# Normalised gated mixing and convolution block with a gated embedding branch

A Trainium2 kernel in raw Bass, and a series of changes to it. Each change is traced through the code, then its result is given.

The kernel walks the sequence in blocks of 512 rows, and each block runs 46 weight units (`V`, `T`, `O`, `P`, `G`) on the tensor engine into six rotating `acc` banks. The sync engine streams weights, `x` and `p` in, while the scalar and vector engines (with gpsimd for the low part of the first two units) split the operands into a high and a low float32r part, so that three matmuls give one product. Scalar and vector work is laid out in slots 4 to 49, where slot `s` splits unit `s + 1` and, up to slot 46, consumes the product of unit `s - 1`. Semaphore counts computed from the block and unit number order the engines, among them `quarters`, `w_lo_ready`, `rstd_ready`, `x2_ready` and `squares_done`. While block `b` runs, the `x` tiles of block `b + 1` are loaded into `x_in`, squared, normalised and transposed.

## The inputs

The reference program's inputs, by name, type and shape:

~~~text
x: float32 [1, 2048, 1024]
p: float32 [1, 1, 2048, 256]
norm_g: float32 [1, 1024]
w_in: float32 [1, 1024, 3584]
ln_v_g: float32 [1, 512]
ln_v_b: float32 [1, 512]
w_s: float32 [1, 4, 128, 128]
b_s: float32 [1, 4, 128]
conv_w: float32 [1, 512, 3]
w_out: float32 [1, 1024, 1024]
ple_norm_g: float32 [1, 1024]
w_ple_gate: float32 [1, 1024, 1024]
w_ple_proj: float32 [1, 256, 1024]
final_g: float32 [1024]
~~~

## The kernel

This version passes the check below.

~~~python
from contextlib import ExitStack
import concourse.bass as bass
from concourse import mybir
P = 128
HALF = 512
F32 = mybir.dt.float32
F32R = mybir.dt.float32r
I32 = mybir.dt.int32
BF16 = mybir.dt.bfloat16
ALU = mybir.AluOpType
ACT = mybir.ActivationFunctionType
EPS = 1e-6
RSQRT_MAGIC = 0x5F3759DF
NEWTON_ROUNDS = 3
V0, T0, O0, G0, UNITS = 0, 4, 28, 36, 46
Q = 4 * UNITS
PARTS = ("z_a", "u", "h", "gate_c", "gate_b", "z_b")
O_CHUNKS = ((4, 5), (6, 7), (0, 1), (2, 3))
def unit_kind(u):
    if u < T0:
        return "V", 0, u
    if u < O0:
        return "T", (u - T0) // 6, (u - T0) % 6
    if u < G0:
        return "O", (u - O0) // 4, (u - O0) % 4
    half, part = divmod(u - G0, 5)
    return ("P", half, 0) if part == 0 else ("G", half, part - 1)
READERS = (["act"] * 4 + ["dve", "dve", "act", "dve", "dve", "dve"] * 4 + ["dve"] * 8 + ["act"] * 16)
ACC_BANKS = 6
ACT_READS = READERS.count("act")
DVE_READS = READERS.count("dve")
def acc_index(u, tile):
    kind, a, part = unit_kind(u)
    if kind == "V":
        return tile
    if kind == "T":
        return u
    if kind == "O":
        return 28 + 4 * a + tile
    return 36 + 8 * a + (4 if kind == "G" else 0) + tile
def reads_through(n):
    return READERS[:n + 1].count(READERS[n])
JOBS_AFTER = {
    27: [("mix", 0, 0), ("mix", 1, 0)],
    28: [("mix", 2, 0), ("mix", 3, 0)],
    29: [("xt", 0, 0), ("xt", 0, 1)],
    30: [("pt", 0, 0), ("pt", 1, 0)],
    31: [("xt", 1, 0), ("xt", 1, 1)],
    32: [("x1t", 0, 0), ("x1t", 1, 0)],
    33: [("x1t", 2, 0), ("x1t", 3, 0)],
    36: [("x1t", 0, 1), ("x1t", 1, 1)],
    37: [("x1t", 2, 1), ("x1t", 3, 1)],
    41: [("xt", 2, 0), ("xt", 2, 1)],
    42: [("xt", 3, 0), ("xt", 3, 1)],
}
JOBS = sum(len(v) for v in JOBS_AFTER.values())
PRO_JOBS = 10
def jobs_of(last):
    return [(u, job) for u in sorted(JOBS_AFTER) for job in JOBS_AFTER[u] if not (last and job[0] == "xt")]
def build(nc, x, p, norm_g, w_in, ln_v_g, ln_v_b, w_s, b_s, conv_w, w_out, ple_norm_g, w_ple_gate,
          w_ple_proj, final_g, out):
    _, seq, d = x.shape
    width = ln_v_g.shape[1]
    heads, chunk = b_s.shape[1], b_s.shape[2]
    ple = p.shape[3]
    KC = d // P
    TILES = HALF // P
    BLOCKS = seq // HALF
    KP = ple // P
    assert (KC, TILES, heads, chunk, width, KP) == (8, 4, 4, P, HALF, 2)
    COLUMN0 = {"u": 0, "v": width, "z_a": 2 * width, "h": 3 * width, "gate_b": 4 * width,
               "gate_c": 5 * width, "z_b": 6 * width}
    x_tiles = x[0].rearrange("(b i p) d -> b i p d", i=TILES, p=P)
    x_block = x[0].rearrange("(b i p) d -> b p i d", i=TILES, p=P)
    p_block = p[0, 0].rearrange("(b i p) c -> b p i c", i=TILES, p=P)
    out_tiles = out[0].rearrange("(b i p) d -> b i p d", i=TILES, p=P)
    w_in_k = w_in[0].rearrange("(k p) n -> p k n", p=P)
    w_out_k = w_out[0].rearrange("(k p) n -> p k n", p=P)
    w_gate_k = w_ple_gate[0].rearrange("(k p) n -> p k n", p=P)
    w_proj_k = w_ple_proj[0].rearrange("(k p) n -> p k n", p=P)
    with ExitStack() as ctx:
        def sb(name, shape, dt):
            return ctx.enter_context(nc.sbuf_tensor(name, shape, dt))
        def sem(name):
            return ctx.enter_context(nc.semaphore(name))
        hn_hi = sb("hn_hi", [P, KC, HALF], F32R)
        hn_lo = sb("hn_lo", [P, KC, HALF], F32R)
        mix_hi = sb("mix_hi", [P, KC, HALF], F32R)
        mix_lo = sb("mix_lo", [P, KC, HALF], F32R)
        x1_hi = sb("x1_hi", [P, KC, HALF], F32R)
        x1_lo = sb("x1_lo", [P, KC, HALF], F32R)
        pt_hi = sb("pt_hi", [P, KP, HALF], F32R)
        pt_lo = sb("pt_lo", [P, KP, HALF], F32R)
        wst_hi = sb("wst_hi", [P, heads, P], F32R)
        wst_lo = sb("wst_lo", [P, heads, P], F32R)
        w_hi = sb("w_hi", [P, 2, 2 * HALF], F32R)
        w_lo = sb("w_lo", [P, 2, 2 * HALF], F32R)
        ones_r = sb("ones_r", [P, P], F32R)
        w_raw = sb("w_raw", [P, 2, 2 * HALF], F32)
        x_in = sb("x_in", [P, 2, d], F32)
        x_res = sb("x_res", [P, TILES, d], F32)
        norm_b = sb("norm_b", [P, d], F32)
        final_b = sb("final_b", [P, d], F32)
        uz = sb("uz", [P, TILES, HALF], F32)
        v_raw = sb("v_raw", [P, TILES, HALF], F32)
        mix_add = sb("mix_add", [P, heads, P], F32)
        p_nat = sb("p_nat", [P, TILES, ple], F32)
        ident = sb("ident", [P, P], F32)
        xc = sb("xc", [P, HALF + 2], F32)
        xc_tail = sb("xc_tail", [P, heads, 2], F32)
        conv = sb("conv", [P, HALF], F32)
        h_copy = sb("h_copy", [P, HALF], F32)
        gate = sb("gate", [P, 2, HALF], F32)
        branch = sb("branch", [P, 2, HALF], F32)
        square = sb("square", [P, d], BF16)
        ln_g_c = sb("ln_g_c", [P, heads], F32)
        ln_b_c = sb("ln_b_c", [P, heads], F32)
        conv_c = sb("conv_c", [P, heads, 3], F32)
        ple_c = sb("ple_c", [P, KC], F32)
        bn = sb("bn", [P, TILES, 6], F32)
        mean_var = sb("mean_var", [P, TILES, 2], F32)
        sums = sb("sums", [P, 16], F32)
        var = sb("var", [P, 16], F32)
        shifted = sb("shifted", [P, 16], I32)
        rstd = sb("rstd", [P, 16], F32)
        newton = sb("newton", [P, 16], F32)
        warm = sb("warm", [P, 2], F32)
        C_V, C_X, C_X1, C_X2 = 0, 4, 8, 12
        acc = ctx.enter_context(nc.psum_tensor("acc", [P, ACC_BANKS, HALF], F32))
        small = ctx.enter_context(nc.psum_tensor("small", [P, 2, HALF], F32))
        w_landed = [sem("w_landed0"), sem("w_landed1")]
        x_first_landed = [sem(f"x_first_landed{i}") for i in range(TILES)]
        x_in_landed = [sem("x_in_landed0"), sem("x_in_landed1")]
        x_res_landed = sem("x_res_landed")
        p_landed = sem("p_landed")
        norm_landed = sem("norm_landed")
        const_landed = sem("const_landed")
        out_stored = sem("out_stored")
        quarters = sem("quarters")
        mix_done = sem("mix_done")
        xt_done = sem("xt_done")
        pt_done = sem("pt_done")
        x1t_done = sem("x1t_done")
        wst_done = sem("wst_done")
        w_hi_ready = sem("w_hi_ready")
        acc_read_act = sem("acc_read_act")
        sigmoid_ready = sem("sigmoid_ready")
        branch_hi_ready = sem("branch_hi_ready")
        v_hi_ready = sem("v_hi_ready")
        small_hi_ready = sem("small_hi_ready")
        squares_done = sem("squares_done")
        w_lo_ready = sem("w_lo_ready")
        acc_read_dve = sem("acc_read_dve")
        small_read = sem("small_read")
        v_norm_ready = sem("v_norm_ready")
        v_lo_ready = sem("v_lo_ready")
        branch_ready = sem("branch_ready")
        branch_lo_ready = sem("branch_lo_ready")
        xn_ready = sem("xn_ready")
        x2_ready = sem("x2_ready")
        y_ready = sem("y_ready")
        rstd_ready = sem("rstd_ready")
        vec_step = sem("vec_step")
        ident_ready = sem("ident_ready")
        masked = sem("masked")
        pool_set = sem("pool_set")
        VEC_PRO, VEC_BLOCK = 23, 92
        EVENTS_PRO, EVENTS = 2, 5
        block = ctx.enter_context(nc.Block())
        def w_source(u):
            kind, a, part = unit_kind(u % UNITS)
            if kind == "V":
                return w_in_k[:, 2 * part:2 * part + 2, COLUMN0["v"]:COLUMN0["v"] + HALF]
            if kind == "T":
                c = COLUMN0[PARTS[part]] + a * P
                return w_in_k[:, :, c:c + P]
            cols = slice(a * HALF, (a + 1) * HALF)
            if kind == "O":
                k = O_CHUNKS[part][0]
                return w_out_k[:, k:k + 2, cols]
            if kind == "P":
                return w_proj_k[:, :, cols]
            return w_gate_k[:, 2 * part:2 * part + 2, cols]
        def w_view(t, u):
            k = KC if unit_kind(u % UNITS)[0] == "T" else 2
            return t[:, u % 2, :].rearrange("p (k n) -> p k n", k=k)
        def quarter(b, u, tile=3):
            return b * Q + 4 * u + tile + 1
        def event(b, e):
            return b * EVENTS + EVENTS_PRO + e + 1
        def over_blocks(eng, body):
            with eng.Fori(0, BLOCKS - 1) as b:
                body(b, False)
            body(BLOCKS - 1, True)
        @block.sync
        def _(sp):
            def load_w(b, u):
                if not (isinstance(b, int) and b == 0 and u < 2):
                    sp.wait_ge(w_lo_ready, b * UNITS + u - 1)
                sp.dma_start(w_view(w_raw, u), w_source(u)).then_inc(w_landed[u % 2], 16)
            sp.sem_inc(out_stored, 16 * TILES)
            for i in range(TILES):
                sp.dma_start(x_res[:, i, :], x_tiles[0, i]).then_inc(x_first_landed[i], 16)
                if i == 1:
                    load_w(0, 0)
                    sp.dma_start(norm_b[:, :], norm_g[0:1, :].to_broadcast([P, d])).then_inc(norm_landed, 16)
            load_w(0, 1)
            sp.dma_start(uz[:, 0, :].rearrange("t (h s) -> t h s", h=heads),
                         w_s[0].rearrange("h t s -> t h s")).then_inc(const_landed, 16)
            sp.dma_start(uz[:, 1, :], b_s.rearrange("l h t -> l (h t)").to_broadcast([P, heads * P])).then_inc(const_landed, 16)
            load_w(0, 2)
            with nc.allow_non_contiguous_dma(reason="a few hundred parameters, once"):
                sp.dma_start(ln_g_c[:, :], ln_v_g[0].rearrange("(h p) -> p h", p=P)).then_inc(const_landed, 16)
                sp.dma_start(ln_b_c[:, :], ln_v_b[0].rearrange("(h p) -> p h", p=P)).then_inc(const_landed, 16)
                sp.dma_start(conv_c[:, :, :], conv_w[0].rearrange("(h p) k -> p h k", p=P)).then_inc(const_landed, 16)
                sp.dma_start(ple_c[:, :], ple_norm_g[0].rearrange("(k p) -> p k", p=P)).then_inc(const_landed, 16)
            load_w(0, 3)
            sp.dma_start(final_b[:, :], final_g.rearrange("(l n) -> l n", l=1).to_broadcast([P, d])).then_inc(const_landed, 16)
            for u in range(4, 8):
                load_w(0, u)
            def body(b, last):
                for u in range(8, UNITS if last else UNITS + 8):
                    load_w(b, u)
                    if u == 12:
                        sp.wait_ge(out_stored, (b + 1) * (16 * TILES))
                        sp.wait_ge(xt_done, b * 8 + 8)
                        sp.dma_start(x_res[:, :, :], x_block[b]).then_inc(x_res_landed, 16)
                        sp.dma_start(p_nat[:, :, :], p_block[b]).then_inc(p_landed, 16)
                    if u == 8 and not last:
                        for i in (0, 1):
                            sp.wait_ge(xt_done, b * 8 + 6 + 2 * i)
                            sp.dma_start(x_in[:, i, :], x_tiles[b + 1, i]).then_inc(x_in_landed[i], 16)
                    if u in (31, 33) and not last:
                        i = 2 if u == 31 else 3
                        sp.wait_ge(xt_done, b * 8 + 8 + 2 * (i - 1))
                        sp.dma_start(x_in[:, i % 2, :], x_tiles[b + 1, i]).then_inc(x_in_landed[i % 2], 16)
                for i in range(TILES):
                    sp.wait_ge(y_ready, b * TILES + i + 1)
                    sp.dma_start(out_tiles[b, i], x_res[:, i, :]).then_inc(out_stored, 16)
            over_blocks(sp, body)
            sp.wait_ge(out_stored, (BLOCKS + 1) * TILES * 16)
        @block.gpsimd
        def _(pool):
            pool.memset(warm[:, 0:1], 0.0).then_inc(pool_set, 1)
            pool.memset(ident[:, :], 0.0).then_inc(pool_set, 1)
            pool.memset(xc_tail[:, :, :], 0.0).then_inc(pool_set, 1)
            pool.wait_ge(pool_set, 3)
            pool.affine_select(out=ident[:, :], in_=ident[:, :], compare_op=ALU.not_equal, fill=1.0, base=0,
                               pattern=[[-1, P]], channel_multiplier=1).then_inc(ident_ready, 1)
            for u in (0, 1):
                pool.wait_ge(w_hi_ready, u + 1)
                pool.tensor_tensor(w_lo[:, u, :], w_raw[:, u, :], w_hi[:, u, :].bitcast(F32),
                                   ALU.subtract).then_inc(w_lo_ready, 1)
            pool.wait_ge(const_landed, 16 * 7)
            wsn = uz[:, 0, :].rearrange("t (h s) -> t h s", h=heads)
            pool.affine_select(out=wsn, in_=wsn, compare_op=ALU.is_ge, fill=0.0, base=0,
                               pattern=[[0, heads], [-1, P]], channel_multiplier=1).then_inc(masked, 1)
        @block.tensor
        def _(pe):
            def product(ps, left_hi, left_lo, right_hi, right_lo, first, last):
                pe.matmul(ps, left_hi, right_hi, start=first, stop=False)
                pe.matmul(ps, left_hi, right_lo, start=False, stop=False)
                return pe.matmul(ps, left_lo, right_hi, start=False, stop=last)
            def wait_bank(b, n):
                if n >= ACC_BANKS:
                    m = n - ACC_BANKS
                    if READERS[m] == "act":
                        pe.wait_ge(acc_read_act, b * ACT_READS + ACT_READS + reads_through(m))
                    else:
                        pe.wait_ge(acc_read_dve, b * DVE_READS + reads_through(m))
                else:
                    m = max(i for i in range(len(READERS)) if i % ACC_BANKS == n)
                    pe.wait_ge(acc_read_act, b * ACT_READS + reads_through(m))
            def unit(b, u, tiles=range(TILES)):
                kind, a, part = unit_kind(u)
                pe.wait_ge(w_lo_ready, b * UNITS + u + 1)
                hi, lo = w_view(w_hi, u), w_view(w_lo, u)
                if kind == "T":
                    n = acc_index(u, 0)
                    wait_bank(b, n)
                    for k in range(KC):
                        ins = product(acc[:, n % ACC_BANKS, :], hi[:, k, :], lo[:, k, :],
                                      hn_hi[:, k, :], hn_lo[:, k, :], k == 0, k == KC - 1)
                        if k % 2:
                            ins.then_inc(quarters, 1)
                    return
                left_hi, left_lo, k0, first, last = {
                    "V": (hn_hi, hn_lo, 2 * part, part == 0, part == 3),
                    "O": (mix_hi, mix_lo, O_CHUNKS[part][0], part == 0, part == 3),
                    "P": (pt_hi, pt_lo, 0, True, True),
                    "G": (x1_hi, x1_lo, 2 * part, part == 0, part == 3),
                }[kind]
                for i in tiles:
                    n = acc_index(u, i)
                    if first:
                        wait_bank(b, n)
                    for kk in range(2):
                        k, t = k0 + kk, slice(i * P, (i + 1) * P)
                        ins = product(acc[:, n % ACC_BANKS, :], left_hi[:, k, t], left_lo[:, k, t],
                                      hi[:, kk, :], lo[:, kk, :], first and kk == 0, last and kk == 1)
                    ins.then_inc(quarters, 1)
            def transposes(bank, sources, done):
                for n, s in enumerate(sources):
                    ins = pe.transpose(small[:, bank, n * P:(n + 1) * P], s, ident[:, :])
                ins.then_inc(done, 1)
            def first_xt(i):
                pe.wait_ge(xn_ready, i + 1)
                for half in range(2):
                    if i:
                        pe.wait_ge(small_read, 2 * i + half - 1)
                    transposes(half, [x_res[:, i, (4 * half + k) * P:(4 * half + k + 1) * P] for k in range(4)], xt_done)
            def first_v(i):
                pe.wait_ge(small_read, 2 * i + 2)
                unit(0, 0, (i,))
            pe.wait_ge(ident_ready, 1)
            first_xt(0)
            first_xt(1)
            first_v(0)
            first_xt(2)
            first_v(1)
            first_xt(3)
            first_v(2)
            first_v(3)
            pe.wait_ge(masked, 1)
            transposes(0, [uz[:, 0, h * P:(h + 1) * P] for h in range(heads)], wst_done)
            pe.wait_ge(small_read, 9)
            pe.matmul(small[:, 1, :], ones_r[:, :], wst_hi[:, :, :], start=True, stop=False)
            pe.matmul(small[:, 1, :], ones_r[:, :], wst_lo[:, :, :], start=False, stop=True).then_inc(wst_done, 1)
            def body(b, last):
                index = {job: n for n, (_, job) in enumerate(jobs_of(last))}
                def small_count(job):
                    return b * JOBS + PRO_JOBS + index[job] + 1
                for u in range(1, UNITS if last else UNITS + 1):
                    if u == UNITS:
                        pe.wait_ge(small_read, b * JOBS + PRO_JOBS + JOBS)
                        unit(b + 1, 0)
                        continue
                    kind, a, part = unit_kind(u)
                    if kind == "O" and a == 0:
                        pe.wait_ge(branch_lo_ready, b * 8 + 2 * (part + 1))
                    if kind == "P" and a == 0:
                        pe.wait_ge(small_read, small_count(("pt", 1, 0)))
                    if kind == "G" and a == 0 and part in (0, 2):
                        pe.wait_ge(small_read, small_count(("x1t", 3, part // 2)))
                    unit(b, u)
                    for job in JOBS_AFTER.get(u, ()):
                        if job not in index:
                            continue
                        what, i, half = job
                        n = index[job]
                        pe.wait_ge(small_read, b * JOBS + PRO_JOBS + n - 1)
                        if what == "mix":
                            pe.wait_ge(v_lo_ready, b * TILES + TILES)
                            for c in range(TILES):
                                hs = slice(i * P, (i + 1) * P)
                                ins = product(small[:, n % 2, c * P:(c + 1) * P], x1_hi[:, c, hs], x1_lo[:, c, hs],
                                              wst_hi[:, i, :], wst_lo[:, i, :], True, True)
                            ins.then_inc(mix_done, 1)
                        elif what == "xt":
                            pe.wait_ge(xn_ready, b * TILES + TILES + i + 1)
                            xt_bank = n % 2
                            transposes(xt_bank, [x_in[:, i % 2, (4 * half + k) * P:(4 * half + k + 1) * P]
                                                 for k in range(4)], xt_done)
                        elif what == "pt":
                            pe.wait_ge(p_landed, b * 16 + 16)
                            transposes(n % 2, [p_nat[:, t, i * P:(i + 1) * P] for t in range(TILES)], pt_done)
                        else:
                            pe.wait_ge(acc_read_dve, b * DVE_READS + reads_through(28 + 4 * half + i))
                            transposes(n % 2, [x_res[:, i, (4 * half + k) * P:(4 * half + k + 1) * P]
                                               for k in range(4)], x1t_done)
            over_blocks(pe, body)
        @block.scalar
        def _(act):
            act.sem_inc(acc_read_act, ACT_READS)
            def sigmoid_table():
                act.activation(warm[:, 1:2], warm[:, 0:1], ACT.Sigmoid)
            def split_hi(b, u):
                act.wait_ge(w_landed[u % 2], (b * (UNITS // 2) + u // 2 + 1) * 16)
                if not (isinstance(b, int) and b == 0 and u < 2):
                    act.wait_ge(quarters, b * Q + 4 * (u - 1))
                if unit_kind(u % UNITS)[0] == "G":
                    k = 2 * unit_kind(u)[2]
                    for kk in range(2):
                        ins = act.activation(w_view(w_hi, u)[:, kk, :], w_view(w_raw, u)[:, kk, :], ACT.Copy,
                                             scale=ple_c[:, k + kk:k + kk + 1])
                else:
                    ins = act.activation(w_hi[:, u % 2, :], w_raw[:, u % 2, :], ACT.Copy)
                ins.then_inc(w_hi_ready, 1)
            def squares(source, col, done):
                if done is not None:
                    act.wait_ge(squares_done, done)
                act.activation(square[:, :], source, ACT.Square, accum_out=sums[:, col:col + 1]).then_inc(squares_done, 1)
            def small_hi(bank, target):
                k = target.shape[1]
                act.activation(target, small[:, bank, :].rearrange("p (k n) -> p k n", k=k),
                               ACT.Copy).then_inc(small_hi_ready, 1)
            def hn_part(t, i, half):
                return t[:, 4 * half:4 * half + 4, i * P:(i + 1) * P]
            act.wait_ge(pool_set, 1)
            sigmoid_table()
            for i in range(TILES):
                act.wait_ge(x_first_landed[i], 16)
                squares(x_res[:, i, :], C_X + i, i or None)
                if i % 2:
                    split_hi(0, i // 2)
            for i in range(TILES):
                for half in range(2):
                    act.wait_ge(xt_done, 2 * i + half + 1)
                    small_hi(half, hn_part(hn_hi, i, half))
            act.wait_ge(wst_done, 1)
            small_hi(0, wst_hi[:, :, :])
            for u in range(2, 5):
                split_hi(0, u)
            PRO_HI, HI_JOBS = 9, JOBS - heads
            def body(b, last):
                jobs = jobs_of(last)
                sigmoid_table()
                for slot in range(4, 50):
                    if not last or slot + 1 < UNITS:
                        split_hi(b, slot + 1)
                    kind, a, part = unit_kind(slot - 1) if slot <= UNITS else ("end", 0, 0)
                    if slot == 4:
                        for i in range(TILES):
                            act.wait_ge(quarters, quarter(b, 3, i))
                            act.activation(v_raw[:, i, :], acc[:, acc_index(3, i) % ACC_BANKS, :], ACT.Copy).then_inc(acc_read_act, 1)
                    if kind == "T":
                        bank = acc[:, acc_index(slot - 1, 0) % ACC_BANKS, :]
                        what = PARTS[part]
                        if what in ("z_a", "z_b"):
                            g = 0 if what == "z_a" else 1
                            act.wait_ge(quarters, quarter(b, slot - 1))
                            if a:
                                if g == 0:
                                    act.wait_ge(acc_read_dve, b * DVE_READS + 5 * (a - 1) + 2)
                                else:
                                    act.wait_ge(branch_ready, b * 8 + a)
                            act.activation(gate[:, g, :], bank, ACT.Sigmoid).then_inc(sigmoid_ready, 1)
                        if what == "u":
                            act.wait_ge(v_norm_ready, b * TILES + a + 1)
                            act.activation(x1_hi[:, a, :], v_raw[:, a, :], ACT.Copy).then_inc(v_hi_ready, 1)
                        if what == "h":
                            act.wait_ge(quarters, quarter(b, slot - 1))
                            if a:
                                act.wait_ge(acc_read_dve, b * DVE_READS + 5 * (a - 1) + 3)
                            act.activation(h_copy[:, :], bank, ACT.Copy).then_inc(acc_read_act, 1)
                        if what == "z_b":
                            act.wait_ge(branch_ready, b * 8 + a + 1)
                            act.activation(mix_hi[:, 4 + a, :], branch[:, a % 2, :], ACT.Copy).then_inc(branch_hi_ready, 1)
                    if kind == "P":
                        for i in range(TILES):
                            act.wait_ge(quarters, quarter(b, slot - 1, i))
                            act.activation((uz, v_raw)[a][:, i, :], acc[:, acc_index(slot - 1, i) % ACC_BANKS, :],
                                           ACT.Copy).then_inc(acc_read_act, 1)
                    if kind == "G" and part == 3:
                        if a == 0:
                            act.wait_ge(rstd_ready, event(b, 1 if last else 2))
                        for i in range(TILES):
                            act.wait_ge(quarters, quarter(b, slot - 1, i))
                            if 4 * a + i >= 2:
                                act.wait_ge(x2_ready, b * 8 + 4 * a + i - 1)
                            act.activation(gate[:, i % 2, :], acc[:, acc_index(slot - 1, i) % ACC_BANKS, :],
                                           ACT.Sigmoid, scale=rstd[:, C_X1 + i:C_X1 + i + 1]).then_inc(acc_read_act, 1)
                    for n, (u, (what, i, half)) in enumerate(jobs):
                        if u != slot - 1:
                            continue
                        if what == "mix":
                            act.wait_ge(branch_ready, b * 8 + 4 + i + 1)
                            act.activation(mix_hi[:, i, :], branch[:, i % 2, :], ACT.Copy).then_inc(branch_hi_ready, 1)
                        elif what == "xt":
                            act.wait_ge(xt_done, b * 8 + 8 + 2 * i + half + 1)
                            small_hi(n % 2, hn_part(hn_hi, i, half))
                        elif what == "pt":
                            act.wait_ge(pt_done, b * KP + i + 1)
                            small_hi(n % 2, pt_hi[:, i:i + 1, :])
                        else:
                            act.wait_ge(x1t_done, b * 8 + 4 * half + i + 1)
                            small_hi(n % 2, hn_part(x1_hi, i, half))
                    if slot == 10 and not last:
                        for i in (0, 1):
                            act.wait_ge(x_in_landed[i], (b * 2 + 1) * 16)
                            squares(x_in[:, i, :], C_X + i, b * 12 + 4 + i)
                    if slot == 34 and not last:
                        for i in (2, 3):
                            act.wait_ge(x_in_landed[i % 2], (b * 2 + 2) * 16)
                            squares(x_in[:, i % 2, :], C_X + i, b * 12 + 4 + i)
                    if slot == 37:
                        for i in range(TILES):
                            act.wait_ge(acc_read_dve, b * DVE_READS + 25 + i)
                            squares(x_res[:, i, :], C_X1 + i, b * 12 + 4 + (0 if last else 4) + i)
                    if slot == 47:
                        for i in range(TILES):
                            act.wait_ge(x2_ready, b * 8 + 4 + i + 1)
                            squares(x_res[:, i, :], C_X2 + i, b * 12 + 4 + (4 if last else 8) + i)
            over_blocks(act, body)
        @block.vector
        def _(dve):
            steps = [0]
            def mark(ins):
                steps[0] += 1
                ins.then_inc(vec_step, 1)
            def step(b, ins):
                mark(ins)
                wait_steps(b)
            def wait_steps(b):
                if b is None:
                    dve.wait_ge(vec_step, steps[0])
                else:
                    dve.wait_ge(vec_step, b * VEC_BLOCK + VEC_PRO + steps[0])
            def split_lo(b, u):
                dve.wait_ge(w_hi_ready, b * UNITS + u + 1)
                if unit_kind(u % UNITS)[0] == "G":
                    k = 2 * unit_kind(u)[2]
                    for kk in range(2):
                        ins = dve.scalar_tensor_tensor(
                            out=w_view(w_lo, u)[:, kk, :], in0=w_view(w_raw, u)[:, kk, :],
                            scalar=ple_c[:, k + kk:k + kk + 1], in1=w_view(w_hi, u)[:, kk, :].bitcast(F32),
                            op0=ALU.mult, op1=ALU.subtract)
                else:
                    ins = dve.tensor_tensor(w_lo[:, u % 2, :], w_raw[:, u % 2, :],
                                            w_hi[:, u % 2, :].bitcast(F32), ALU.subtract)
                ins.then_inc(w_lo_ready, 1)
            def small_lo(bank, hi, lo):
                k = lo.shape[1]
                dve.tensor_tensor(lo, small[:, bank, :].rearrange("p (k n) -> p k n", k=k),
                                  hi.bitcast(F32), ALU.subtract).then_inc(small_read, 1)
            def hn_part(t, i, half):
                return t[:, 4 * half:4 * half + 4, i * P:(i + 1) * P]
            def mean_squares(b, c0, c1):
                step(b, dve.tensor_scalar(var[:, c0:c1], sums[:, c0:c1], 1.0 / d, EPS, ALU.mult, ALU.add))
            def rsqrt(b, c0, c1):
                y, v, t = (m[:, c0:c1] for m in (rstd, var, newton))
                step(b, dve.tensor_scalar(shifted[:, c0:c1], v.bitcast(I32), 1, None, ALU.logical_shift_right))
                step(b, dve.tensor_scalar(y.bitcast(I32), shifted[:, c0:c1], -1.0, float(RSQRT_MAGIC),
                                          ALU.mult, ALU.add))
                for r in range(NEWTON_ROUNDS):
                    step(b, dve.scalar_tensor_tensor(out=t, in0=y, scalar=-0.5, in1=y, op0=ALU.mult, op1=ALU.mult))
                    step(b, dve.tensor_tensor(t, t, v, ALU.mult))
                    ins = dve.scalar_tensor_tensor(out=y, in0=t, scalar=1.5, in1=y, op0=ALU.add, op1=ALU.mult)
                    if r < NEWTON_ROUNDS - 1:
                        step(b, ins)
                ins.then_inc(rstd_ready, 1)
            def normalise_x(tile, i):
                dve.scalar_tensor_tensor(out=tile, in0=tile, scalar=rstd[:, C_X + i:C_X + i + 1], in1=norm_b[:, :],
                                         op0=ALU.mult, op1=ALU.mult).then_inc(xn_ready, 1)
            def first_lo(i):
                for half in range(2):
                    dve.wait_ge(small_hi_ready, 2 * i + half + 1)
                    small_lo(half, hn_part(hn_hi, i, half), hn_part(hn_lo, i, half))
            step(None, dve.memset(ones_r[:, :].bitcast(F32), 1.0))
            for pair in range(2):
                c0 = C_X + 2 * pair
                dve.wait_ge(squares_done, 2 * pair + 2)
                mean_squares(None, c0, c0 + 2)
                rsqrt(None, c0, c0 + 2)
                if pair == 0:
                    dve.wait_ge(norm_landed, 16)
                dve.wait_ge(rstd_ready, pair + 1)
                normalise_x(x_res[:, 2 * pair, :], 2 * pair)
                normalise_x(x_res[:, 2 * pair + 1, :], 2 * pair + 1)
                first_lo(2 * pair)
                if pair:
                    first_lo(3)
                else:
                    first_lo(1)
            dve.wait_ge(w_lo_ready, 2)
            dve.wait_ge(small_hi_ready, 9)
            small_lo(0, wst_hi[:, :, :], wst_lo[:, :, :])
            for u in range(2, 5):
                split_lo(0, u)
                if u == 2:
                    dve.wait_ge(wst_done, 2)
                    dve.wait_ge(const_landed, 16 * 7)
                    for h in range(heads):
                        ins = dve.scalar_tensor_tensor(
                            out=mix_add[:, h, :], in0=small[:, 1, h * P:(h + 1) * P], scalar=ln_b_c[:, h:h + 1],
                            in1=uz[:, 1, h * P:(h + 1) * P], op0=ALU.mult, op1=ALU.add)
                    ins.then_inc(small_read, 1)
            assert steps[0] == VEC_PRO
            PRO_HI, HI_JOBS = 9, JOBS - heads
            def body(b, last):
                steps[0] = 0
                jobs = jobs_of(last)
                for slot in range(4, 50):
                    if not last or slot + 1 < UNITS:
                        split_lo(b, slot + 1)
                    kind, a, part = unit_kind(slot - 1) if slot <= UNITS else ("end", 0, 0)
                    if slot == 4:
                        for i in range(TILES):
                            dve.wait_ge(acc_read_act, b * ACT_READS + ACT_READS + i + 1)
                            if i:
                                wait_steps(b)
                            mark(dve.bn_stats(bn[:, i, :], v_raw[:, i, :]))
                            if i:
                                mark(dve.bn_aggr(mean_var[:, i - 1, :], bn[:, i - 1, :]))
                        wait_steps(b)
                        mark(dve.tensor_scalar(var[:, C_V:C_V + 3], mean_var[:, 0:3, 1], EPS, None, ALU.add))
                        mark(dve.bn_aggr(mean_var[:, 3, :], bn[:, 3, :]))
                        wait_steps(b)
                        step(b, dve.tensor_scalar(var[:, C_V + 3:C_V + 4], mean_var[:, 3:4, 1], EPS, None, ALU.add))
                        rsqrt(b, C_V, C_V + 4)
                    if kind == "T":
                        bank = acc[:, acc_index(slot - 1, 0) % ACC_BANKS, :]
                        reads = b * DVE_READS + 5 * a
                        what = PARTS[part]
                        dve.wait_ge(quarters, quarter(b, slot - 1)) if what != "h" else None
                        if what == "z_a":
                            dve.wait_ge(sigmoid_ready, b * 8 + 2 * a + 1)
                            dve.tensor_tensor(gate[:, 0, :], bank, gate[:, 0, :], ALU.mult).then_inc(acc_read_dve, 1)
                        if what == "u":
                            dve.wait_ge(acc_read_dve, reads + 1)
                            dve.tensor_tensor(uz[:, a, :], bank, gate[:, 0, :], ALU.mult).then_inc(acc_read_dve, 1)
                            if a == 0:
                                dve.wait_ge(rstd_ready, event(b, 0))
                            dve.tensor_scalar(v_raw[:, a, :], v_raw[:, a, :], mean_var[:, a, 0:1],
                                              rstd[:, C_V + a:C_V + a + 1], ALU.subtract, ALU.mult).then_inc(v_norm_ready, 1)
                            dve.wait_ge(v_norm_ready, b * TILES + a + 1)
                            dve.wait_ge(v_hi_ready, b * TILES + a + 1)
                            dve.tensor_tensor(x1_lo[:, a, :], v_raw[:, a, :], x1_hi[:, a, :].bitcast(F32),
                                              ALU.subtract).then_inc(v_lo_ready, 1)
                        if what == "gate_c":
                            step(b, dve.tensor_copy(xc[:, 0:2], xc_tail[:, a, :]))
                            dve.wait_ge(acc_read_act, b * ACT_READS + ACT_READS + 4 + a + 1)
                            dve.tensor_tensor(xc[:, 2:], bank, h_copy[:, :], ALU.mult).then_inc(acc_read_dve, 1)
                            dve.wait_ge(acc_read_dve, reads + 3)
                            step(b, dve.tensor_scalar(conv[:, :], xc[:, 0:HALF], conv_c[:, a, 0:1], None, ALU.mult))
                            for k in (1, 2):
                                step(b, dve.scalar_tensor_tensor(out=conv[:, :], in0=xc[:, k:k + HALF],
                                                                 scalar=conv_c[:, a, k:k + 1], in1=conv[:, :],
                                                                 op0=ALU.mult, op1=ALU.add))
                            step(b, dve.tensor_copy(xc_tail[:, a, :], xc[:, HALF:HALF + 2]))
                        if what == "gate_b":
                            dve.tensor_tensor(conv[:, :], bank, conv[:, :], ALU.mult).then_inc(acc_read_dve, 1)
                        if what == "z_b":
                            dve.wait_ge(sigmoid_ready, b * 8 + 2 * a + 2)
                            dve.tensor_tensor(gate[:, 1, :], bank, gate[:, 1, :], ALU.mult).then_inc(acc_read_dve, 1)
                            dve.wait_ge(acc_read_dve, reads + 5)
                            dve.tensor_tensor(branch[:, a % 2, :], gate[:, 1, :], conv[:, :], ALU.mult).then_inc(branch_ready, 1)
                            dve.wait_ge(branch_ready, b * 8 + a + 1)
                            dve.wait_ge(branch_hi_ready, b * 8 + a + 1)
                            dve.tensor_tensor(mix_lo[:, 4 + a, :], branch[:, a % 2, :], mix_hi[:, 4 + a, :].bitcast(F32),
                                              ALU.subtract).then_inc(branch_lo_ready, 1)
                    if kind == "O" and part == 3:
                        if a == 0:
                            dve.wait_ge(x_res_landed, b * 16 + 16)
                        for i in range(TILES):
                            dve.wait_ge(quarters, quarter(b, slot - 1, i))
                            xh = x_res[:, i, a * HALF:(a + 1) * HALF]
                            dve.tensor_tensor(xh, acc[:, acc_index(slot - 1, i) % ACC_BANKS, :], xh, ALU.add).then_inc(acc_read_dve, 1)
                    if kind == "G" and part == 3:
                        for i in range(TILES):
                            dve.wait_ge(acc_read_act, b * ACT_READS + ACT_READS + 12 + 8 * a + i + 1)
                            pp = (uz, v_raw)[a][:, i, :]
                            step(b, dve.tensor_tensor(pp, gate[:, i % 2, :], pp, ALU.mult))
                            xh = x_res[:, i, a * HALF:(a + 1) * HALF]
                            dve.tensor_tensor(xh, pp, xh, ALU.add).then_inc(x2_ready, 1)
                    hi_jobs = 0
                    for n, (u, (what, i, half)) in enumerate(jobs):
                        if u == slot - 1:
                            if what == "mix":
                                br = branch[:, i % 2, :]
                                dve.wait_ge(mix_done, b * heads + i + 1)
                                dve.scalar_tensor_tensor(
                                    out=br.rearrange("p (c t) -> p c t", c=TILES),
                                    in0=small[:, n % 2, :].rearrange("p (c t) -> p c t", c=TILES),
                                    scalar=ln_g_c[:, i:i + 1],
                                    in1=mix_add[:, i:i + 1, :].to_broadcast([P, TILES, P]),
                                    op0=ALU.mult, op1=ALU.add).then_inc(small_read, 1)
                                dve.wait_ge(small_read, b * JOBS + PRO_JOBS + n + 1)
                                dve.tensor_tensor(br, br, uz[:, i, :], ALU.mult).then_inc(branch_ready, 1)
                                dve.wait_ge(branch_ready, b * 8 + 4 + i + 1)
                                dve.wait_ge(branch_hi_ready, b * 8 + 4 + i + 1)
                                dve.tensor_tensor(mix_lo[:, i, :], br, mix_hi[:, i, :].bitcast(F32),
                                                  ALU.subtract).then_inc(branch_lo_ready, 1)
                            else:
                                dve.wait_ge(small_hi_ready, b * HI_JOBS + PRO_HI + hi_jobs + 1)
                                if what == "pt":
                                    small_lo(n % 2, pt_hi[:, i:i + 1, :], pt_lo[:, i:i + 1, :])
                                else:
                                    th, tl = (hn_hi, hn_lo) if what == "xt" else (x1_hi, x1_lo)
                                    small_lo(n % 2, hn_part(th, i, half), hn_part(tl, i, half))
                        if what != "mix":
                            hi_jobs += 1
                    if not last:
                        if slot in (11, 39):
                            c0 = C_X if slot == 11 else C_X + 2
                            dve.wait_ge(squares_done, b * 12 + 4 + (2 if slot == 11 else 4))
                            mean_squares(b, c0, c0 + 2)
                            rsqrt(b, c0, c0 + 2)
                        for i in {17: (0,), 23: (1,), 40: (2, 3)}.get(slot, ()):
                            if i in (0, 2):
                                dve.wait_ge(rstd_ready, event(b, 1 + i))
                            normalise_x(x_in[:, i % 2, :], i)
                    if slot == 38:
                        dve.wait_ge(squares_done, b * 12 + 4 + (4 if last else 8))
                        mean_squares(b, C_X1, C_X1 + 4)
                        rsqrt(b, C_X1, C_X1 + 4)
                    if slot == 47:
                        dve.wait_ge(squares_done, b * 12 + 4 + (8 if last else 12))
                        mean_squares(b, C_X2, C_X2 + 4)
                        rsqrt(b, C_X2, C_X2 + 4)
                    if slot == 49:
                        dve.wait_ge(rstd_ready, event(b, 2 if last else 4))
                        for i in range(TILES):
                            dve.scalar_tensor_tensor(out=x_res[:, i, :], in0=x_res[:, i, :],
                                                     scalar=rstd[:, C_X2 + i:C_X2 + i + 1], in1=final_b[:, :],
                                                     op0=ALU.mult, op1=ALU.mult).then_inc(y_ready, 1)
                if not last:
                    assert steps[0] == VEC_BLOCK, steps[0]
            over_blocks(dve, body)
_INS = ["x", "p", "norm_g", "w_in", "ln_v_g", "ln_v_b", "w_s", "b_s", "conv_w", "w_out", "ple_norm_g",
        "w_ple_gate", "w_ple_proj", "final_g"]
def kernel(**inputs):
    import numpy as _np
    import concourse.bacc as _bacc
    from concourse import mybir as _mybir
    from concourse.bass_utils import run_bass_kernel_spmd as _run
    nc = _bacc.Bacc("TRN2", target_bir_lowering=False, num_devices=1)
    arrays, args = {}, []
    for name in _INS:
        a = _np.ascontiguousarray(inputs[name])
        arrays[f"in_{name}_dram"] = a
        args.append(nc.dram_tensor(f"in_{name}_dram", a.shape, _mybir.dt.from_np(a.dtype), kind="ExternalInput").ap())
    out = nc.dram_tensor("out_dram", inputs["x"].shape, _mybir.dt.float32, kind="ExternalOutput").ap()
    build(nc, *args, out)
    r = _run(nc, [arrays], core_ids=[0])
    return r.results[0]["out_dram"]
~~~

## The check

Each version is built for the chip and then run in the instruction-level simulator with its race detector on. The run must end, and the outputs must be finite and agree with the reference within bounds. A version can fail by a data race (a PSUM bank conflict among them), a semaphore race, a deadlock, NaN or inf, wrong values, a read of memory that it has not written, or a refusal by the build. The simulator fills memory that was never written with NaN and refuses most reads of bytes that still belong to an earlier tile.

## Change 1, to the kernel above

~~~diff
--- before.py
+++ after.py
@@ -681,14 +681,14 @@
                         if what != "mix":
                             hi_jobs += 1
                     if not last:
-                        if slot in (11, 39):
+                        if slot in (11, 35):
                             c0 = C_X if slot == 11 else C_X + 2
                             dve.wait_ge(squares_done, b * 12 + 4 + (2 if slot == 11 else 4))
                             mean_squares(b, c0, c0 + 2)
                             rsqrt(b, c0, c0 + 2)
-                        for i in {17: (0,), 23: (1,), 40: (2, 3)}.get(slot, ()):
+                        for i in {17: (0,), 23: (1,), 39: (2,), 40: (3,)}.get(slot, ()):
                             if i in (0, 2):
-                                dve.wait_ge(rstd_ready, event(b, 1 + i))
+                                dve.wait_ge(rstd_ready, event(b, 1 + i // 2))
                             normalise_x(x_in[:, i % 2, :], i)
                     if slot == 38:
                         dve.wait_ge(squares_done, b * 12 + 4 + (4 if last else 8))
~~~

The rsqrt of columns `C_X + 2` moves from slot 39 to slot 35, tile 2 is normalised at slot 39, and the vector engine's `rstd_ready` target is renumbered. Two things are to be checked: whether the `C_X1` columns of `rstd` are final when the scalar engine's `Sigmoid` reads them, and whether the `squares_done` wait at slot 35 can be met without later vector work.

With `slot in (11, 35)` a block other than the last raises `rstd_ready` at slots 4, 11, 35, 38 and 47, so `event(b, 2)` is now reached by `C_X + 2` and `C_X1` is one later. Before each `Sigmoid` at slot 41, however, the scalar engine also waits for `quarter(b, slot - 1, i)` of unit 40. The tensor engine starts unit 40 at `w_lo_ready` of `b * UNITS + 41`, which `split_lo(b, 40)` gives at vector slot 39, behind the slot 38 `rsqrt`. The Trainium skill (PSUM) states that the VectorE queue is strict FIFO and that an engine-attached increment fires on completion. The `C_X1` columns are final when read.

The slot 35 wait asks for `b * 12 + 8` squares: twelve of each earlier block, four of the prologue, two of slot 10, two of slot 34. The vector engine has by then passed `split_lo(b, 36)`, which needs scalar slot 35, behind those squares. The loads for the slot 34 squares depend on the transposes of tiles 0 and 1, normalised at slots 17 and 23. Tile 2 waits for `event(b, 2)`, the slot 35 signal, and tile 3 follows it.

Verdict: it passes the check.

Result: the version passed the check.

## Change 2, on top of change 1

~~~diff
--- before.py
+++ after.py
@@ -216,17 +216,16 @@
                 sp.dma_start(ple_c[:, :], ple_norm_g[0].rearrange("(k p) -> p k", p=P)).then_inc(const_landed, 16)
             load_w(0, 3)
             sp.dma_start(final_b[:, :], final_g.rearrange("(l n) -> l n", l=1).to_broadcast([P, d])).then_inc(const_landed, 16)
-            for u in range(4, 8):
-                load_w(0, u)
+            load_w(0, 4)
             def body(b, last):
-                for u in range(8, UNITS if last else UNITS + 8):
+                for u in range(5, UNITS if last else UNITS + 5):
                     load_w(b, u)
                     if u == 12:
                         sp.wait_ge(out_stored, (b + 1) * (16 * TILES))
                         sp.wait_ge(xt_done, b * 8 + 8)
                         sp.dma_start(x_res[:, :, :], x_block[b]).then_inc(x_res_landed, 16)
                         sp.dma_start(p_nat[:, :, :], p_block[b]).then_inc(p_landed, 16)
-                    if u == 8 and not last:
+                    if u == 5 and not last:
                         for i in (0, 1):
                             sp.wait_ge(xt_done, b * 8 + 6 + 2 * i)
                             sp.dma_start(x_in[:, i, :], x_tiles[b + 1, i]).then_inc(x_in_landed[i], 16)
@@ -449,11 +448,13 @@
                     if kind == "P":
                         for i in range(TILES):
                             act.wait_ge(quarters, quarter(b, slot - 1, i))
-                            act.activation((uz, v_raw)[a][:, i, :], acc[:, acc_index(slot - 1, i) % ACC_BANKS, :],
+                            if a:
+                                act.wait_ge(x2_ready, b * 8 + i + 1)
+                            act.activation(uz[:, i, :], acc[:, acc_index(slot - 1, i) % ACC_BANKS, :],
                                            ACT.Copy).then_inc(acc_read_act, 1)
                     if kind == "G" and part == 3:
                         if a == 0:
-                            act.wait_ge(rstd_ready, event(b, 1 if last else 2))
+                            act.wait_ge(rstd_ready, event(b, 1 if last else 3))
                         for i in range(TILES):
                             act.wait_ge(quarters, quarter(b, slot - 1, i))
                             if 4 * a + i >= 2:
@@ -475,7 +476,7 @@
                         else:
                             act.wait_ge(x1t_done, b * 8 + 4 * half + i + 1)
                             small_hi(n % 2, hn_part(x1_hi, i, half))
-                    if slot == 10 and not last:
+                    if slot == 8 and not last:
                         for i in (0, 1):
                             act.wait_ge(x_in_landed[i], (b * 2 + 1) * 16)
                             squares(x_in[:, i, :], C_X + i, b * 12 + 4 + i)
@@ -649,10 +650,9 @@
                     if kind == "G" and part == 3:
                         for i in range(TILES):
                             dve.wait_ge(acc_read_act, b * ACT_READS + ACT_READS + 12 + 8 * a + i + 1)
-                            pp = (uz, v_raw)[a][:, i, :]
-                            step(b, dve.tensor_tensor(pp, gate[:, i % 2, :], pp, ALU.mult))
+                            step(b, dve.tensor_tensor(uz[:, i, :], gate[:, i % 2, :], uz[:, i, :], ALU.mult))
                             xh = x_res[:, i, a * HALF:(a + 1) * HALF]
-                            dve.tensor_tensor(xh, pp, xh, ALU.add).then_inc(x2_ready, 1)
+                            dve.tensor_tensor(xh, uz[:, i, :], xh, ALU.add).then_inc(x2_ready, 1)
                     hi_jobs = 0
                     for n, (u, (what, i, half)) in enumerate(jobs):
                         if u == slot - 1:
@@ -686,7 +686,8 @@
                             dve.wait_ge(squares_done, b * 12 + 4 + (2 if slot == 11 else 4))
                             mean_squares(b, c0, c0 + 2)
                             rsqrt(b, c0, c0 + 2)
-                        for i in {17: (0,), 23: (1,), 39: (2,), 40: (3,)}.get(slot, ()):
+                        if slot in (29, 30, 40, 41):
+                            i = {29: 0, 30: 1, 40: 2, 41: 3}[slot]
                             if i in (0, 2):
                                 dve.wait_ge(rstd_ready, event(b, 1 + i // 2))
                             normalise_x(x_in[:, i % 2, :], i)
~~~

Weight prefetch shortens to five units, `x_in` loads and squares move earlier, normalisation moves to slots 29, 30, 40 and 41, `uz` serves both `P` halves, and the `Sigmoid` waits for event 3. Two things are to be checked: whether each `normalise_x` precedes every vector wait that depends on its `xt` transposes, and whether `x2_ready` protects `uz[:, i, :]` until its first-half reads end.

`normalise_x` closes vector slots 29, 30, 40 and 41. The `xt` jobs follow units 29, 31, 41 and 42, and the vector waits on their `small_hi_ready` stand in slots 30, 32, 42 and 43, so each tile is normalised at least one slot before. The sync engine holds at `u` 31 and 33 for the transposes of tiles 0 and 1; the first needs vector slots up to 29 and the second up to 31, which split units up to 30 and 32, whose loads are already issued. Slot 49 splits unit 50, and `range(5, UNITS + 5)` issues 50 before the `y_ready` waits.

In half 0 each `uz[:, i, :]` is read at vector slot 41 by the multiply and then by the add, and the add raises `x2_ready` to `b * 8 + i + 1`. The scalar engine waits for exactly that count before writing tile i at slot 42, and vector slot 41 needs nothing of the scalar engine behind the `Sigmoid` of scalar slot 41. Both vector lines now name `uz`.

`rstd_ready` rises at slots 4, 11, 35, 38 and 47, so `event(b, 3)` is the `C_X1` signal that `Sigmoid` needs.

Verdict: it passes the check.

Result: the version passed the check.

## Change 3, on top of change 2

~~~diff
--- before.py
+++ after.py
@@ -686,10 +686,9 @@
                             dve.wait_ge(squares_done, b * 12 + 4 + (2 if slot == 11 else 4))
                             mean_squares(b, c0, c0 + 2)
                             rsqrt(b, c0, c0 + 2)
-                        if slot in (29, 30, 40, 41):
-                            i = {29: 0, 30: 1, 40: 2, 41: 3}[slot]
+                        for i in {17: (0,), 23: (1,), 40: (2, 3)}.get(slot, ()):
                             if i in (0, 2):
-                                dve.wait_ge(rstd_ready, event(b, 1 + i // 2))
+                                dve.wait_ge(rstd_ready, event(b, 1 + i))
                             normalise_x(x_in[:, i % 2, :], i)
                     if slot == 38:
                         dve.wait_ge(squares_done, b * 12 + 4 + (4 if last else 8))
~~~

Normalisation of the `x_in` tiles moves to slots 17, 23 and 40, and the `rstd_ready` target for tile 2 becomes `event(b, 3)`. Two things are to be checked: whether `event(b, 3)` is signalled by vector work before slot 40 and implies that the `C_X + 2` columns are final, and whether `squares` has read `x_in` before slots 17 and 23 overwrite it.

In the version it starts from, `rsqrt` runs at slots 4, 11, 35, 38 and 47 of a block that is not the last, and each run ends with one increment of `rstd_ready`. `event(b, 3)` is `b * 5 + 6`, the fourth of these, raised at slot 38 for `C_X1`. That run waits for the scalar squares of slot 37, which wait for the `acc_read_dve` counts `b * DVE_READS + 25 + i` and need no vector work past slot 36. The fourth count includes the third, raised by the closing write of the `C_X + 2` columns, so these are final at slot 40 for tiles 2 and 3. Tile 0 waits for `event(b, 1)`, the slot 11 signal.

The scalar engine reads tiles 0 and 1 in `squares` at slot 8. The vector engine waits at slot 11 for `squares_done` of `b * 12 + 4 + 2`, which counts both reads, and only then writes `x_in` at slots 17 and 23. Tiles 2 and 3 are covered by the slot 35 wait for `b * 12 + 8`. The transposes of tiles 0 to 3 follow units 29, 31, 41 and 42, each behind the `xn_ready` count of its own tile's write.

Verdict: it passes the check.

Result: the version passed the check.

## Change 4, to the kernel above

~~~diff
--- before.py
+++ after.py
@@ -453,7 +453,7 @@
                                            ACT.Copy).then_inc(acc_read_act, 1)
                     if kind == "G" and part == 3:
                         if a == 0:
-                            act.wait_ge(rstd_ready, event(b, 1 if last else 2))
+                            act.wait_ge(rstd_ready, event(b, 1 if last else 3))
                         for i in range(TILES):
                             act.wait_ge(quarters, quarter(b, slot - 1, i))
                             if 4 * a + i >= 2:
~~~

In every block but the last, the scalar engine's wait before the gate `Sigmoid` rises from `event(b, 2)` to `event(b, 3)` on `rstd_ready`. Two things are to be checked: whether the vector engine can signal `event(b, 3)` at slot 39 without scalar work that follows this wait, and whether that count implies that the `C_X1` columns of `rstd` are final.

In this kernel `rstd_ready` rises at slots 4, 11, 38, 39 and 47 of a block that is not the last, so `event(b, 3)` is the slot 39 signal for `C_X + 2`. The scalar wait stands in slot 41. Vector slot 39 opens with `split_lo(b, 40)`, which needs `split_hi(b, 40)` of scalar slot 39. Its `squares_done` wait is for `b * 12 + 4 + 4`, reached by the squares of scalar slot 34. Slot 38 needs the four squares of scalar slot 37 and the `x1t` copies of scalar slot 38. All of these precede the new wait on the scalar engine, so the vector engine reaches the signal without that wait having been passed.

The count for `event(b, 3)` is `b * 5 + 6`. Only the last line of `rsqrt` raises it, and the slot 38 run over `C_X1` to `C_X1 + 4` supplies the fifth step, `b * 5 + 5`. A count of `b * 5 + 6` therefore contains that increment, which is attached to the closing write of those columns. The `Sigmoid` reads `rstd[:, C_X1 + i:C_X1 + i + 1]` after they are final, and the last block keeps `event(b, 1)`.

Verdict: it passes the check.

Result: the version passed the check.

## Change 5, on top of change 2

~~~diff
--- before.py
+++ after.py
@@ -454,7 +454,7 @@
                                            ACT.Copy).then_inc(acc_read_act, 1)
                     if kind == "G" and part == 3:
                         if a == 0:
-                            act.wait_ge(rstd_ready, event(b, 1 if last else 3))
+                            act.wait_ge(rstd_ready, event(b, 1 if last else 2))
                         for i in range(TILES):
                             act.wait_ge(quarters, quarter(b, slot - 1, i))
                             if 4 * a + i >= 2:
~~~

In every block but the last, the scalar engine's wait before the gate `Sigmoid` drops from `event(b, 3)` to `event(b, 2)` on `rstd_ready`. Two things are to be checked: whether the `C_X1` columns of `rstd` are final when the `Sigmoid` reads them, and whether the `quarters` wait before that read can be met only after the vector engine's slot 38 `rsqrt`.

In the version it starts from, `rstd_ready` rises at slots 4, 11, 35, 38 and 47 of a block that is not the last. `event(b, 2)` is `b * 5 + 5`, raised at slot 35 for `C_X + 2`, while the `C_X1` columns are signalled at slot 38 with `b * 5 + 6`. The `rstd_ready` wait alone thus leaves the `C_X1` write unordered, and the next line of the same branch, `act.wait_ge(quarters, quarter(b, slot - 1, i))`, can order it.

At slot 41 that line names unit 40, count `b * 184 + 160 + i + 1`. The tensor engine enters unit 40 only after `w_lo_ready` reaches `b * 46 + 41`. The increment to 41 is on the last instruction of `split_lo(b, 40)`, first in vector slot 39 and behind all of the slot 38 `rsqrt`. By the Trainium skill (PSUM), the VectorE queue is strict FIFO and an increment attached to an engine instruction fires on its completion. Each `quarters` count thus follows the final `C_X1` write, and the `Sigmoid` reads finished columns in both halves.

Verdict: it passes the check.

Result: the version passed the check.

## Change 6, on top of change 4

~~~diff
--- before.py
+++ after.py
@@ -688,7 +688,7 @@
                             rsqrt(b, c0, c0 + 2)
                         for i in {17: (0,), 23: (1,), 40: (2, 3)}.get(slot, ()):
                             if i in (0, 2):
-                                dve.wait_ge(rstd_ready, event(b, 1 + i))
+                                dve.wait_ge(rstd_ready, event(b, 1 + i // 2))
                             normalise_x(x_in[:, i % 2, :], i)
                     if slot == 38:
                         dve.wait_ge(squares_done, b * 12 + 4 + (4 if last else 8))
~~~

The vector engine's `rstd_ready` target before `normalise_x` of tile 2 changes from `event(b, 3)` to `event(b, 2)`, while tile 0 keeps `event(b, 1)`. Two things are to be checked: whether the slot 39 `rsqrt` write of the `C_X + 2` columns is complete before `normalise_x` reads them at slot 40, and whether `event(b, 2)` counts the `rsqrt` that tile 2 needs.

At slot 39 the last line of `rsqrt` writes `y`, columns 6 and 7 of `rstd`. In the final Newton round that write takes no `step`, so it raises only `rstd_ready`, and the `vec_step` waits cover no more than the multiply before it. Slot 40 begins with `split_lo(b, 41)`, which waits for `w_hi_ready`. The scalar engine gives that after `quarters` through unit 39, whose weights were split at slot 38, so this wait orders nothing after the slot 39 write.

`rstd_ready` rises at slots 4, 11, 38, 39 and 47. `event(b, 2)` is `b * 5 + 5`, the slot 38 signal for `C_X1`; the run that tile 2 needs brings `b * 5 + 6`. The wait is satisfied before the slot 39 write is signalled, and `normalise_x` reads `rstd[:, C_X + i:C_X + i + 1]` with no semaphore between.

The Trainium skill (VectorE: DVE Perf Modes) reports that one intervening Vector op removes such a stale read on a chip, and `split_lo(b, 41)` is one, so what breaks is the check's demand for a semaphore: a data race on `rstd`.

Verdict: it fails with a data race.

Result: the version failed with a data race.

~~~text
RaceCondition: Single-core race (core 0)
READ(rstd) without proper synchronization with prior op WRITE(rstd) which is DVE instruction #234, but this READ is only synchronized with DVE instructions through #233.
Prior Instruction I-5387 : DVE TensorScalarPtr wait:S[vec_step]>=R[DVE_tmp_5384] out=[dt.float32@rstd_set+6:[[16, 128], [1, 2]]] in=[dt.float32@newton_set+6:[[16, 128], [1, 2]], 1.5, dt.float32@rstd_set+6:[[16, 128], [1, 2]]] op0=AluOpType.add reverse0=False op1=AluOpType.mult reverse1=False apply_transpose=False is_tensor_scalar_addr=False is_scalar_tensor_tensor=True is_tensor_tensor_scan=False negate_second_output=False  update:S[rstd_ready]++1
[cut]
~~~

## Change 7, on top of change 2

~~~diff
--- before.py
+++ after.py
@@ -476,7 +476,7 @@
                         else:
                             act.wait_ge(x1t_done, b * 8 + 4 * half + i + 1)
                             small_hi(n % 2, hn_part(x1_hi, i, half))
-                    if slot == 8 and not last:
+                    if slot == 10 and not last:
                         for i in (0, 1):
                             act.wait_ge(x_in_landed[i], (b * 2 + 1) * 16)
                             squares(x_in[:, i, :], C_X + i, b * 12 + 4 + i)
~~~

The scalar engine's `squares` of the first two `x_in` tiles move from slot 8 to slot 10. Two things are to be checked: whether the scalar engine can reach slot 10 and finish both `squares` without vector work that follows the `squares_done` wait at slot 11, and whether the `squares_done` counts still name the same operations in the same order.

At slot 10 the scalar engine first runs `split_hi(b, 11)` and then the `z_b` branch of unit 9. That branch waits for `branch_ready` of `b * 8 + 1`, which the vector engine raises in its own slot 10 once `sigmoid_ready` is given. Then come the two `squares`, whose `x_in_landed` counts belong to loads issued after unit 5. Those loads wait for `xt_done` up to `b * 8 + 8`, the transposes made before this block, and stand behind `load_w(b, 5)`, whose `w_lo_ready` count of `b * 46 + 4` also predates the slots of this block. The vector engine begins slot 11 with `split_lo(b, 12)`, which needs `split_hi(b, 12)` of scalar slot 11, behind the squares. Nothing after the `squares_done` wait is required, so no circle forms.

A block that is not the last makes twelve squares: two, two, four and four. With the first pair at slot 10 the others remain at slots 34, 37 and 47, and no squares stand at slots 8 or 9 to be overtaken. The pair still waits on `b * 12 + 4 + i`, and the vector targets `b * 12 + 4 + 2`, `+ 4`, `+ 8` and `+ 12` each close the same group. Tile 0 of `x_in` is first overwritten at slot 29.

Verdict: it passes the check.

Result: the version passed the check.
